# Two transformer layers with windowed and differential attention and gated feed-forward blocks

A Trainium2 kernel in Tile, and a series of changes to it. Each change is traced through the code, then its result is given.

The kernel runs six 128-row tiles, which form two sequences, through four sub-blocks: a windowed attention with sinks, a gated feed-forward block, a differential attention and a second feed-forward block. Operands are split into a float32r high part and a low part, and TensorE accumulates three products per pair in PSUM banks of the shared tag "ps". Weights stream in through `fetch` and `load` on the sync queue into a small ring, while ScalarE and VectorE split them into `whi` and `wlo` tiles. Between sub-blocks the residual rows `x` are stored to DRAM tiles `xd{i}_{t}` and read back through two "x" slots. Tile orders all of this from the tracked reads and writes, and `issue_after` fixes the issue order of certain loads.

## The inputs

The reference program's inputs, by name, type and shape:

~~~text
x_prompt: float32 [1, 256, 1024]
x_sample: float32 [1, 512, 1024]
norm_mix_pre: float32 [2, 1024]
norm_mix_post: float32 [2, 1024]
norm_ffn_pre: float32 [2, 1024]
norm_ffn_post: float32 [2, 1024]
a_w_in: float32 [1, 1024, 1536]
a_w_o: float32 [1, 1024, 1024]
a_sinks: float32 [1, 16]
b_w_in: float32 [1, 1024, 3072]
b_w_o: float32 [1, 1024, 1024]
b_lambda_q1: float32 [1, 64]
b_lambda_k1: float32 [1, 64]
b_lambda_q2: float32 [1, 64]
b_lambda_k2: float32 [1, 64]
b_subln: float32 [1, 128]
ffn_w_gate_up: float32 [2, 1024, 5632]
ffn_w_down: float32 [2, 2816, 1024]
~~~

## The kernel

This version passes the check below. Parts that the changes do not touch are left out, as marked.

~~~python
import math
from contextlib import ExitStack
import concourse.bass as bass
import concourse.tile as tile
from concourse import mybir
from concourse._compat import with_exitstack
from concourse.masks import make_identity
F32 = mybir.dt.float32
F32R = mybir.dt.float32r
BF16 = mybir.dt.bfloat16
AF = mybir.ActivationFunctionType
ALU = mybir.AluOpType
AX = mybir.AxisListType
PSUM = bass.MemoryType.PSUM
P = 128
D = 1024
KT = D // P
HD = 64
DFF = 2816
NCH = DFF // P
NPAIR = NCH // 2
DOWN = ("b11", "t1", "t2", "b22", "t3", "t4")
RING = 5
NGRP = (NPAIR + 1) // 2
RAW = {"w": 2, "y": 2, "tt": 2, "rb": 2}
AHEAD = 4
TAIL = 3
SEQS = ((0, 2), (2, 4))
NT = 6
HALF = 384
EPS = 1e-6
MASK = -3.0e38
LAMBDA_INIT = 0.8 - 0.6 * math.exp(-0.3)
def seq_of(t):
    for first, n in SEQS:
        if first <= t < first + n:
            return first, n
    raise ValueError(t)
# ... lines 39 to 58 left out
):
    nc = tc.nc
    const = ctx.enter_context(tc.tile_pool(name="const", bufs=1))
    dram = ctx.enter_context(tc.tile_pool(name="dram", bufs=1, space=bass.MemoryType.DRAM))
    xpool = ctx.enter_context(tc.tile_pool(name="xpool", bufs=2))
    wpool = ctx.enter_context(tc.tile_pool(name="wpool", bufs=6))
    gpool = ctx.enter_context(tc.tile_pool(name="gpool", bufs=1))
    hpool = ctx.enter_context(tc.tile_pool(name="hpool", bufs=1))
    scr = ctx.enter_context(tc.tile_pool(name="scr", bufs=3))
    small = ctx.enter_context(tc.tile_pool(name="small", bufs=8))
    ps = ctx.enter_context(tc.tile_pool(name="ps", bufs=8, space=PSUM))
    def bank(name):
        return ps.tile([P, 512], F32, tag="ps", name=name)
    ident = const.tile([P, P], F32, name="ident")
    make_identity(nc, ident)
    ident_r = const.tile([P, P], F32R, name="ident_r")
    nc.vector.tensor_copy(out=ident_r, in_=ident)
    ident_b = const.tile([P, P], BF16, name="ident_b")
    nc.vector.tensor_copy(out=ident_b, in_=ident)
    masks = []
    for name, step, mult in (("mask_l", 1, -1), ("mask_r", -1, 1)):
        m = const.tile([P, P], BF16, name=name)
# ... lines 81 to 86 left out
    cos_sb = const.tile([P, 4, HD], F32, name="cos_sb")
    sin_sb = const.tile([P, 4, HD], F32, name="sin_sb")
    mhalf = const.tile([P, 8], F32, name="mhalf")
    nc.vector.memset(mhalf, -0.5)
    eps_sb = const.tile([P, 2], F32, name="eps_sb")
    nc.vector.memset(eps_sb[:, 0:1], EPS)
    nc.vector.memset(eps_sb[:, 1:2], P * EPS)
    sink = const.tile([P, 16], F32, name="sink")
    nsink = const.tile([P, 16], F32, name="nsink")
    subl = const.tile([P, 1], F32, name="subl")
    nlam = const.tile([P, 1], F32, name="nlam")
    def small_inputs():
        nc.sync.dma_start(out=cos_sb, in_=cos)
        nc.sync.dma_start(out=sin_sb, in_=sin)
        nc.sync.dma_start(out=sink, in_=sinks.partition_broadcast(P))
        nc.sync.dma_start(out=subl, in_=subln.rearrange("(p o) -> p o", o=1))
        lam_in = const.tile([P, 4, HD], F32, name="lam_in")
        nc.sync.dma_start(out=lam_in, in_=lams.partition_broadcast(P))
        lam_parts.append(lam_in)
    lam_parts = []
    def small_tables():
# ... lines 108 to 110 left out
        lprod = const.tile([P, 2, HD], F32, name="lprod")
        nc.vector.tensor_tensor(out=lprod, in0=lam_in[:, 0:2, :], in1=lam_in[:, 2:4, :], op=ALU.mult)
        lsum = const.tile([P, 2], F32, name="lsum")
        nc.vector.tensor_reduce(out=lsum, in_=lprod, axis=AX.X, op=ALU.add)
        lexp = const.tile([P, 2], F32, name="lexp")
        nc.scalar.activation(out=lexp, in_=lsum, func=AF.Exp)
        nc.vector.scalar_tensor_tensor(
            out=nlam, in0=lexp[:, 1:2], scalar=-LAMBDA_INIT, in1=lexp[:, 0:1],
            op0=ALU.add, op1=ALU.subtract,
        )
    raw_src, units = [], []
    def plain(src, n):
        units.append(("plain", len(raw_src), n))
        raw_src.append((src, n, "w"))
    for gi in range(4):
        for i in range(4):
            plain(wa[gi, i], 768)
    for n2 in range(2):
        for i in range(4):
# ... lines 130 to 157 left out
    raws, parts, b22s = {}, {}, {}
    state = {"dma": 0, "split": 0, "used": 0, "w": 0, "y": 0, "tt": 0, "rb": 0}
    tpool, dpool = [None], [None]
    quarters = {"tt": [], "rb": []}
    def load(dst, src):
        with ExitStack() as after:
            if dpool[0] is not None:
                after.enter_context(tc.issue_after(state["load"].ins))
            state["load"] = nc.sync.dma_start(out=dst, in_=src)
    def fetch(upto=None):
        while state["dma"] < (len(raw_src) if upto is None else upto):
            i = state["dma"]
            src, n, home = raw_src[i]
            if upto is None and (state[home] >= RAW[home] or home in quarters and dpool[0] is None):
                break
            if RAW["w"] <= i < 4:
                raw = first.tile([P, 768], F32, name=f"wraw{i}")
            elif home == "y":
                raw = new_y(f"wraw{i}")
            elif home in quarters:
                small_one = n < 1024
                raw = dpool[0].tile(
                    [P, n], F32, tag=home + "s" * small_one, name=f"{home}{i}", bufs=1 if small_one else NPAIR // 2)
            else:
                raw = wpool.tile([P, 1024], F32, tag="wraw", name=f"wraw{i}", bufs=RAW["w"])
            if not RAW["w"] <= i < 4:
                state[home] += 1
            load(raw[:, :n], src)
            raws[i] = raw
            state["dma"] += 1
    def two_parts(hi, lo, src):
        state["raw_hi"] = nc.scalar.copy(out=hi, in_=src)
        state["raw_lo"] = nc.vector.tensor_tensor(out=lo, in0=src, in1=hi.bitcast(F32), op=ALU.subtract)
    def prepare(upto):
        while state["split"] < min(upto, len(units)):
# ... lines 193 to 196 left out
            hi = wpool.tile([P, 1024], F32R, tag="whi", name=f"whi{i}", bufs=RING)
            lo = wpool.tile([P, 1024], F32R, tag="wlo", name=f"wlo{i}", bufs=RING)
# ... lines 199 to 202 left out
            elif kind in DOWN:
                raw = raws[r][:, :n] if kind != "t4" else None
                if kind in ("b11", "t1"):
# ... lines 206 to 208 left out
                    state[home] -= 1
                tt = quarters["tt"][0] if kind not in ("b11", "b22") else None
                rb = quarters["rb"][0] if kind in ("b22", "t3") else None
                if kind in ("t1", "t2"):
                    nc.vector.tensor_tensor(out=tt, in0=raw, in1=tt, op=ALU.subtract)
                src = {"b11": raw, "b22": raw, "t3": rb}.get(kind, tt)
            else:
                g, u = (raws[j] for j in r)
                b11, b21, b12, b22 = g[:, :512], g[:, 512:], u[:, :512], u[:, 512:]
                both = xpool.tile([P, 1024], F32R, tag="x", name=f"b22{i}")
                b22s[i] = both[:, :512], both[:, 512:]
                two_parts(*b22s[i], b22)
                nc.vector.tensor_tensor(out=b11, in0=b12, in1=b11, op=ALU.subtract)
                nc.vector.tensor_tensor(out=b12, in0=b12, in1=b22, op=ALU.subtract)
                nc.vector.tensor_tensor(out=b22, in0=b22, in1=b11, op=ALU.subtract)
                nc.vector.tensor_tensor(out=b21, in0=b21, in1=b22, op=ALU.subtract)
                src = u
            with ExitStack() as after:
# ... lines 227 to 230 left out
            if kind == "b22":
                nc.vector.tensor_tensor(out=rb, in0=rb, in1=raw, op=ALU.subtract)
            elif kind == "t3":
                nc.vector.tensor_tensor(out=tt, in0=raw, in1=tt, op=ALU.subtract)
            if kind in DOWN:
                if kind in ("t1", "t2", "t3", "t4"):
# ... lines 237 to 245 left out
            if kind in ("plain", "t14", "t2", "b22", "t3"):
                for j in r if kind == "t14" else (r,):
                    raws.pop(j)
                    if not RAW["w"] <= j < 4:
                        state[raw_src[j][2]] -= 1
            fetch()
    def take(n):
        i = state["used"]
        state["used"] += n
        prepare(i + n)
        return [parts.pop(j) for j in range(i, i + n)]
    def free(n_live):
        prepare(state["used"] - n_live + RING)
    def split(hi, lo, src):
        state["hi"] = nc.scalar.copy(out=hi, in_=src)
        state["lo"] = nc.vector.tensor_tensor(out=lo, in0=src, in1=hi.bitcast(F32), op=ALU.subtract)
    def product_steps(out, pairs, start=True, stop=True, more=False):
        last = len(pairs) - 1
        def step(i):
            (ah, al), (bh, bl) = pairs[i]
            nc.tensor.matmul(out, ah, bh, start=start and i == 0, stop=False, skip_group_check=more)
            nc.tensor.matmul(out, ah, bl, start=False, stop=False, skip_group_check=more)
            nc.tensor.matmul(out, al, bh, start=False, stop=stop and i == last, skip_group_check=more)
        return [lambda i=i: step(i) for i in range(len(pairs))]
    def products(out, pairs, start=True, stop=True, more=False):
        for s in product_steps(out, pairs, start, stop, more):
            s()
# ... lines 273 to 291 left out
    def placed(a, at, b):
        out = []
        for i in range(len(b) + 1):
            out += [s for s, k in zip(a, at) if k == i] + b[i:i + 1]
        return out
    def rstd(ss, eps, name):
        w = ss.shape[1]
        r = small.tile([P, 8], F32, tag="rstd", name=f"rstd_{name}")
        state["rstd"] = nc.scalar.activation(out=r[:, :w], in_=ss, func=AF.Identity, bias=eps)
        nc.gpsimd.tensor_tensor(out=r[:, :w], in0=r[:, :w], in1=mhalf[:, :w], op=ALU.pow)
        return r[:, :w]
    def row_rstd(src, junk, name):
        ss = small.tile([P, 1], F32, tag="ss", name=f"ss_{name}")
        nc.scalar.activation(out=junk, in_=src, func=AF.Square, scale=D ** -0.5, accum_out=ss)
        return rstd(ss, eps_sb[:, 0:1], name)
    def scaled(y, src, r, g):
        state["scaled"] = nc.vector.scalar_tensor_tensor(out=y, in0=src, scalar=r, in1=g, op0=ALU.mult, op1=ALU.mult)
    def new_y(name):
        return scr.tile([P, D], F32, tag="y", name=f"y_{name}")
    def gain(src, tag, name):
        g = gpool.tile([P, D], F32, tag=tag, name=f"{tag}{name}")
        nc.sync.dma_start(out=g, in_=src.partition_broadcast(P))
        return g
    h_hi = [hpool.tile([P, KT, HALF], F32R, name=f"hhi{i}") for i in range(2)]
    h_lo = [hpool.tile([P, KT, HALF], F32R, name=f"hlo{i}") for i in range(2)]
    def htile(t, k):
        half, at = t // 3, (t % 3) * P
        return h_hi[half][:, k, at:at + P], h_lo[half][:, k, at:at + P]
    x_in = [xp[t * P:(t + 1) * P, :] if t < 2 else xs[(t - 2) * P:(t - 1) * P, :] for t in range(NT)]
    x_out = [yp[t * P:(t + 1) * P, :] if t < 2 else ys[(t - 2) * P:(t - 1) * P, :] for t in range(NT)]
    x_at = [x_in]
    for i in range(3):
        x_at.append([dram.tile([P, D], F32, name=f"xd{i}_{t}") for t in range(NT)])
    x_at.append(x_out)
    def load_x(sub, t):
        x = xpool.tile([P, D], F32, tag="x", name=f"x{sub}_{t}")
        nc.sync.dma_start(out=x, in_=x_at[sub][t])
        return x
    def transposes(src, t, name, scale=None):
        half, at = t // 3, (t % 3) * P
        def step(b):
            tp = bank(f"tp_{name}_{b}")
            for j in range(4):
                k = 4 * b + j
                nc.tensor.transpose(tp[:, j * P:(j + 1) * P], src[:, k * P:(k + 1) * P], ident)
            v = tp.rearrange("p (k n) -> p k n", k=4)
            h4 = h_hi[half][:, 4 * b:4 * b + 4, at:at + P]
            l4 = h_lo[half][:, 4 * b:4 * b + 4, at:at + P]
            if scale is None:
                split(h4, l4, v)
            else:
                nc.scalar.activation(out=h4, in_=v, func=AF.Copy, scale=scale)
                nc.vector.scalar_tensor_tensor(
                    out=l4, in0=v, scalar=scale, in1=h4.bitcast(F32), op0=ALU.mult, op1=ALU.subtract)
        return [lambda: step(0), lambda: step(1)]
    def combine(src, t, name, comb, o):
        at = (t % 3) * P
        def turn(b):
            tp = bank(f"tp_{name}_{b}")
            for j in range(4):
                k = 4 * b + j
                nc.tensor.transpose(tp[:, j * P:(j + 1) * P], src[:, k * P:(k + 1) * P], ident)
            return tp
        v4 = lambda v: v.rearrange("p (k n) -> p k n", k=4)
        into = lambda half, b: tuple(v[half][:, 4 * b:4 * b + 4, at:at + P] for v in (h_hi, h_lo))
        if t < 3:
            for b in range(2):
                tp = turn(b)
                split(*into(0, b), v4(tp))
                nc.scalar.copy(out=o[t][:, b * 512:(b + 1) * 512], in_=tp)
            return
        a11, a12 = o[t - 3][:, :512], o[t - 3][:, 512:]
        s1, a22, s3, s2 = o[t][:, :512], o[t][:, 512:], src[:, :512], src[:, 512:]
        tp1, tp0 = turn(1), turn(0)
        nc.scalar.copy(out=a22, in_=tp1)
        split(*into(1, 1), v4(tp1))
        nc.vector.tensor_tensor(out=s1, in0=tp0, in1=a22, op=ALU.add)
        nc.vector.tensor_tensor(out=s3, in0=tp0, in1=a11, op=ALU.subtract)
        nc.vector.tensor_tensor(out=s2, in0=s1, in1=a11, op=ALU.subtract)
        split(*(v[:, :, at:at + P] for v in comb["s2"]), v4(s2))
        split(*into(1, 0), v4(s3))
        split(*(v[:, :, at:at + P] for v in comb["s1"]), v4(s1))
        nc.vector.tensor_tensor(out=a12, in0=a12, in1=s2, op=ALU.subtract)
        split(*(v[:, :, at:at + P] for v in comb["s4"]), v4(a12))
    def finish(sub, t, o, ssy, x, g, comb):
        r = {}
        m, (ss, y) = o[t], ssy
        def stage_a():
            with tc.high_priority():
                r[0] = rstd(ss[:, 1:2], ss[:, 0:1], f"post{sub}_{t}")
        def stage_b():
            with tc.high_priority():
                state["add"] = nc.vector.scalar_tensor_tensor(
                    out=x, in0=m, scalar=r[0], in1=x, op0=ALU.mult, op1=ALU.add)
                if g is not None:
                    r[1] = row_rstd(x, y, f"pre{sub + 1}_{t}")
            nc.sync.dma_start(out=x_at[sub + 1][t], in_=x)
        def stage_c():
            with tc.high_priority():
                scaled(y, x, r[1], g)
        def stage_d():
            if comb is not None:
                combine(y, t, f"h{sub + 1}_{t}", comb, o)
                return
            for s in transposes(y, t, f"h{sub + 1}_{t}"):
                s()
        return [stage_a, stage_b] + ([stage_c, stage_d] if g is not None else [])
    def last_tile(sub, t, m, ssy, x, r):
        halves = [slice(0, 512), slice(512, 1024)]
        for c, q in zip(halves, (nc.sync, nc.scalar)):
            nc.vector.scalar_tensor_tensor(
                out=x[:, c], in0=m[:, c], scalar=r, in1=x[:, c], op0=ALU.mult, op1=ALU.add)
            q.dma_start(out=x_at[sub + 1][t][:, c], in_=x[:, c])
    def staged(sub, units, o, sq, g, comb=None):
        st = []
        for i, t in enumerate((0, 3, 1, 2, 4, 5) if comb is not None else range(NT)):
            x = load_x(sub, t)
            units[t][0]()
            if i >= 2 and g is not None:
                st[i - 2][2]()
            if i >= 1:
                st[i - 1][1]()
            units[t][1]()
            if i >= 2 and g is not None:
                st[i - 2][3]()
            if g is None and t == NT - 1:
                last_tile(sub, t, o[t], sq[t], x, sq["last"])
                break
            st.append(finish(sub, t, o, sq[t], x, g, comb))
            st[i][0]()
        if g is None:
            return []
        return [st[NT - 2][2], st[NT - 1][1], st[NT - 2][3], st[NT - 1][2], st[NT - 1][3]]
    def rope(ap, dst, src, n, t, name):
        pos = t - seq_of(t)[0]
        t1 = ap.tile([P, n, HD], F32, tag="rope1", name=f"r1_{name}", bufs=1)
        t2 = ap.tile([P, n, HD], F32, tag="rope2", name=f"r2_{name}", bufs=1)
        h = HD // 2
        nc.vector.tensor_tensor(
            out=t1[:, :n], in0=src, in1=cos_sb[:, pos:pos + 1, :].broadcast_to([P, n, HD]), op=ALU.mult)
        nc.vector.tensor_tensor(
            out=t2[:, :n, :h], in0=src[:, :, h:], in1=sin_sb[:, pos:pos + 1, :h].broadcast_to([P, n, h]), op=ALU.mult)
        nc.vector.tensor_tensor(
            out=t2[:, :n, h:], in0=src[:, :, :h], in1=sin_sb[:, pos:pos + 1, h:].broadcast_to([P, n, h]), op=ALU.mult)
        nc.vector.tensor_tensor(out=dst, in0=t1[:, :n], in1=t2[:, :n], op=ALU.add)
    def column_blocks(taken, width):
        return [tuple(w[:, j * width:(j + 1) * width] for w in s) for s in taken for j in range(2)]
    def out_unit(t, wk, o, n2, gp, sq, name):
        pm = bank(name)
        steps = product_steps(pm, [(htile(t, k), wk[k]) for k in range(KT)])
        if t == NT - 1:
            steps = releasing(steps, 4)
        return steps + [lambda: project_end(t, pm, o, n2, gp, sq, name)]
    def project_end(t, pm, o, n2, gp, sq, name):
            if n2 == 0:
                ss, junk = small.tile([P, 2], F32, tag="sso", name=f"ss_{name}"), o[t][:, 512:]
# ... lines 448 to 457 left out
    def mixer_a(gp, g_next, first_steps, o):
        with ExitStack() as st:
            ap = st.enter_context(tc.tile_pool(name="apool", bufs=1, side="right", reuse_waits="tile"))
            kh, kl, vv, q, wk = {}, {}, {}, {}, {}
            pending = {}
            def unit(i):
                gi, t = divmod(i, NT)
                first, n = seq_of(t)
                if t == 0:
                    wk[gi] = column_blocks(take(4), HALF)
                elif t in (2, 4):
                    free(6 - t // 2)
                pm = bank(f"pqa_{i}")
                steps = product_steps(pm[:, :HALF], [(htile(t, k), wk[gi][k]) for k in range(KT)])
                if t == NT - 1:
                    steps = releasing(steps, 4, 2)
                def end():
                    if t == first:
                        vv[gi, first] = ap.tile([P, n, HD], F32, tag=f"v{first}", name=f"va{gi}_{first}", bufs=2)
                    nc.scalar.copy(out=vv[gi, first][:, t - first], in_=pm[:, 320:384])
                    qk = ap.tile([P, 5, HD], F32, tag="qk", name=f"qk{i}", bufs=2)
                    rope(ap, qk, pm[:, :320].rearrange("p (n d) -> p n d", d=HD), 5, t, f"a{i}")
                    sp = ap.tile([P, 5, 2, HD], F32R, tag="sp", name=f"sp{i}", bufs=2)
                    nc.scalar.copy(out=sp[:, :, 0], in_=qk)
                    nc.vector.tensor_tensor(out=sp[:, :, 1], in0=qk, in1=sp.bitcast(F32)[:, :, 0], op=ALU.subtract)
                    def turn():
                        if t == first:
                            kh[gi, first] = ap.tile([P, n * P], F32R, tag=f"kh{first}", name=f"kha{gi}_{first}")
                            kl[gi, first] = ap.tile([P, n * P], F32R, tag=f"kl{first}", name=f"kla{gi}_{first}")
                        q[i] = ap.tile([P, 4, P], F32R, tag="q", name=f"qa{i}", bufs=4)
                        tq, tk = ps.tile([P, 512], F32R, tag="ps", name=f"tqa{i}"), ps.tile([P, 512], F32R, tag="ps", name=f"tka{i}")
                        at = slice((t - first) * P, (t - first + 1) * P)
                        nc.tensor.transpose(tk[:, :P], sp[:, 4].rearrange("p a d -> p (a d)"), ident_r)
                        for j in range(4):
                            nc.tensor.transpose(tq[:, j * P:(j + 1) * P], sp[:, j].rearrange("p a d -> p (a d)"), ident_r)
                        tkf = tk.bitcast(F32)
                        nc.scalar.copy(out=kh[gi, first][:HD, at], in_=tkf[:HD, :P])
                        nc.scalar.copy(out=kh[gi, first][HD:, at], in_=tkf[:HD, :P])
                        nc.scalar.copy(out=kl[gi, first][:HD, at], in_=tkf[HD:, :P])
                        nc.vector.tensor_copy(out=kl[gi, first][HD:, at], in_=tkf[HD:, :P])
                        nc.scalar.copy(out=q[i].rearrange("p h n -> p (h n)"), in_=tq.bitcast(F32))
                    pending[i] = turn
                return steps + [end]
            blocks = {}
            def score(i, j):
                gi, t = divmod(i, NT)
                first, n = seq_of(t)
                k0, k1 = max(first, t - 1), min(first + n, t + 2)
# ... lines 506 to 508 left out
                left, right = k0 < t, k1 > t + 1
                nc.tensor.matmul(s, q[i][:, j], kh[gi, first][:, keys], start=True, stop=False)
                nc.tensor.matmul(s, q[i][:, j], kl[gi, first][:, keys], start=False, stop=not (left or right))
                if left:
                    nc.tensor.matmul(s[:, :P], ident_b, masks[0], start=False, stop=not right)
                if right:
                    nc.tensor.matmul(s[:, (nk - 1) * P:], ident_b, masks[1], start=False, stop=True)
                mx = small.tile([P, 1], F32, tag="mx", name=f"mx{i}_{j}")
                nc.vector.tensor_reduce(out=mx, in_=s, axis=AX.X, op=ALU.max)
                h = gi * 4 + j
                negm = small.tile([P, 1], F32, tag="negm", name=f"negm{i}_{j}")
                nc.vector.tensor_scalar(
# ... lines 521 to 524 left out
                den = small.tile([P, 2], F32, tag="den", name=f"den{i}_{j}")
# ... lines 526 to 530 left out
            def normalize(i, j):
                e, den = blocks[i, j]
                nc.vector.tensor_tensor(out=den[:, 0:1], in0=den[:, 0:1], in1=den[:, 1:2], op=ALU.add)
                nc.vector.reciprocal(out=den[:, 0:1], in_=den[:, 0:1])
                nc.vector.tensor_scalar(out=e, in0=e, scalar1=den[:, 0:1], scalar2=None, op0=ALU.mult)
            eTs = {}
            def turn_e(i, j):
                e, _ = blocks.pop((i, j))
                nk = e.shape[1] // P
                tp = bank(f"tpe{i}_{j}")
                for c in range(nk):
                    nc.tensor.transpose(tp[:, c * P:(c + 1) * P], e[:, c * P:(c + 1) * P], ident)
                if j == 0:
                    eTs[i] = ap.tile([P, 3, 2, 2, P], F32, tag="eT", name=f"eT{i}", bufs=2)
                nc.scalar.copy(
                    out=eTs[i][:, :nk, j % 2, j // 2], in_=tp[:, :nk * P].rearrange("p (c n) -> p c n", c=nk))
            def values(i):
                gi, t = divmod(i, NT)
                first, n = seq_of(t)
                k0, k1 = max(first, t - 1), min(first + n, t + 2)
                po, eT = bank(f"poa{i}"), eTs.pop(i)
                for c in range(k1 - k0):
                    for r in range(2):
                        nc.tensor.matmul(
                            po[r * HD:(r + 1) * HD, :256], vv[gi, first][:, k0 + c - first],
                            eT[:, c, r].rearrange("p h n -> p (h n)"), start=(c == 0), stop=(c == k1 - k0 - 1))
                nc.scalar.copy(out=o[t][:, gi * 256:(gi + 1) * 256], in_=po[:, :256])
            def split_o(t):
                half, at = t // 3, (t % 3) * P
                split(h_hi[half][:, :, at:at + P], h_lo[half][:, :, at:at + P],
                      o[t].rearrange("p (k n) -> p k n", k=KT))
            LAG = 4
# ... lines 563 to 565 left out
            def item(n):
                if n < n_items:
                    score(*items[n])
                if 1 <= n <= n_items:
                    normalize(*items[n - 1])
                if 3 <= n <= n_items + 2:
                    turn_e(*items[n - 3])
# ... lines 573 to 603 left out
    def project(o, layer, sub, turn_o, gp, g_next, wk, sq, done):
        gs = ExitStack()
        gpool2 = gs.enter_context(tc.tile_pool(name=f"comb{layer}", bufs=1, side="right", reuse_waits="tile"))
        comb = {
            n: tuple(gpool2.tile([P, 4, HALF], F32R, name=f"{n}{part}_{layer}") for part in ("hi", "lo"))
            for n in ("s1", "s2", "s4")}
        for t in range(done, NT):
            if turn_o is not None and t + 1 < NT:
                for s in turn_o(t + 1):
                    s()
# ... lines 614 to 617 left out
        for t in range(NT):
            steps = []
            def half(i, t=t, steps=steps):
                if i == 0:
                    steps += out_unit(t, wk, o, 1, gp, sq, f"po{layer}_1_{t}")
                n = len(steps) // 2
                for s in (steps[:n] if i == 0 else steps[n:]):
                    s()
            units[t] = [lambda half=half: half(0), lambda half=half: half(1)]
        return staged(sub, units, o, sq, g_next, comb), comb, gpool2, gs
    def mixer_b(gp, g_next, first_steps, o):
        with ExitStack() as st:
            ap = st.enter_context(tc.tile_pool(name="bpool", bufs=1, side="right", reuse_waits="tile"))
            ssh = [ap.tile([P, 8], F32, name=f"ssh{t}") for t in range(NT)]
            kk, vv, q, wk = {}, {}, {}, {}
            pending = {}
            def unit(i):
# ... lines 635 to 643 left out
                def end():
                    if t == first:
                        vv[h, first] = ap.tile([P, n, P], F32, tag=f"v{first}", name=f"vb{h}_{first}", bufs=2)
                    nc.scalar.copy(out=vv[h, first][:, t - first], in_=pm[:, 256:384])
                    qk = ap.tile([P, 4, HD], F32, tag="qk", name=f"bqk{i}", bufs=2)
                    rope(ap, qk, pm[:, :256].rearrange("p (n d) -> p n d", d=HD), 4, t, f"b{i}")
                    sp = ap.tile([P, 4, 2, HD], F32R, tag="sp", name=f"bsp{i}", bufs=2)
                    s4 = sp.rearrange("p a b d -> p (a b) d")
                    nc.scalar.copy(out=s4[:, 0:4:3], in_=qk[:, 0:2])
                    nc.scalar.copy(out=sp[:, 2], in_=qk[:, 2:4])
                    nc.vector.tensor_tensor(
                        out=s4[:, 1:3], in0=qk[:, 0:2], in1=s4.bitcast(F32)[:, 0:4:3], op=ALU.subtract)
                    nc.vector.tensor_tensor(
                        out=sp[:, 3], in0=qk[:, 2:4], in1=sp.bitcast(F32)[:, 2], op=ALU.subtract)
                    def turn():
                        if t == first:
                            kk[h, first] = ap.tile([P, 3, n * P], F32R, tag=f"k{first}", name=f"kb{h}_{first}")
                        q[i] = ap.tile([P, 2, P], F32R, tag="q", name=f"qb{i}", bufs=5)
                        tq, tk = ps.tile([P, 512], F32R, tag="ps", name=f"tqb{i}"), ps.tile([P, 512], F32R, tag="ps", name=f"tkb{i}")
                        at = slice((t - first) * P, (t - first + 1) * P)
                        for j in range(2):
                            nc.tensor.transpose(tk[:, j * P:(j + 1) * P], sp[:, 2 + j].rearrange("p a d -> p (a d)"), ident_r)
                        for j in range(2):
                            nc.tensor.transpose(tq[:, j * P:(j + 1) * P], sp[:, j].rearrange("p a d -> p (a d)"), ident_r)
                        tkf, k3 = tk.bitcast(F32), kk[h, first]
                        nc.scalar.copy(out=k3[:, 2, at], in_=tkf[:, P:2 * P])
                        nc.scalar.copy(out=k3[:HD, 0, at], in_=tkf[:HD, :P])
                        nc.vector.tensor_copy(out=k3[HD:, 0, at], in_=tkf[:HD, :P])
                        nc.scalar.copy(out=k3[:HD, 1, at], in_=tkf[HD:, :P])
                        nc.vector.tensor_copy(out=k3[HD:, 1, at], in_=tkf[HD:, :P])
                        nc.vector.tensor_copy(out=q[i].rearrange("p h n -> p (h n)"), in_=tq.bitcast(F32)[:, :256])
                    pending[i] = turn
                return steps + [end]
            blocks = {}
            def score(i):
                h, t = divmod(i, NT)
                first, n = seq_of(t)
                den = small.tile([P, 2], F32, tag="den", name=f"bden{i}")
                es = []
                e2 = scr.tile([P, D], F32, tag="y", name=f"be{i}")
                ss = [bank(f"bsc{i}_{c}")[:, :n * P] for c in range(2)]
                for c in range(2):
                    nc.tensor.matmul(ss[c], q[i][:, c], kk[h, first][:, c], start=True, stop=False)
                for c, rows in enumerate((slice(0, HD), slice(HD, P))):
                    nc.tensor.matmul(ss[c], q[i][rows, c], kk[h, first][rows, 2], start=False, stop=True)
                for c, s in enumerate(ss):
                    mx = small.tile([P, 1], F32, tag="mx", name=f"bmx{i}_{c}")
# ... lines 691 to 697 left out
                rden = small.tile([P, 2], F32, tag="rden", name=f"rden{i}")
                nc.vector.reciprocal(out=rden, in_=den)
                rho = small.tile([P, 1], F32, tag="rho", name=f"rho{i}")
# ... lines 701 to 708 left out
            def turn_e(i):
                first, n = seq_of(i % NT)
                a, _ = blocks[i]
                tp = bank(f"tpa{i}")
                for c in range(n):
                    nc.tensor.transpose(tp[:, c * P:(c + 1) * P], a[:, c * P:(c + 1) * P], ident)
                aT = ap.tile([P, 512], F32, tag="eT", name=f"aT{i}", bufs=2)
                nc.scalar.copy(out=aT[:, :n * P], in_=tp[:, :n * P])
                aTs[i] = aT
            def values(i):
# ... lines 719 to 723 left out
                for c in range(n):
                    nc.tensor.matmul(
                        po[:, :P], aT[:, c * P:(c + 1) * P], vv[h, first][:, c],
                        start=(c == 0), stop=(c == n - 1))
                oh = o[t][:, h * P:(h + 1) * P]
                nc.scalar.activation(out=oh, in_=po[:, :P], func=AF.Copy, scale=rden[:, 0:1])
                sq = ap.tile([P, P], F32, tag="sq", name=f"sq{i}")
                nc.scalar.activation(out=sq, in_=oh, func=AF.Square, accum_out=ssh[t][:, h:h + 1])
                if h >= 6:
                    hs = slice(0, 7) if h == 6 else slice(7, 8)
                    r = rstd(ssh[t][:, hs], eps_sb[:, 1:2], f"sub{i}")
                    ov = o[t].rearrange("p (h d) -> p h d", d=P)[:, hs]
                    rb = r.rearrange("p (h o) -> p h o", o=1).broadcast_to([P, hs.stop - hs.start, P])
                    nc.gpsimd.tensor_tensor(out=ov, in0=ov, in1=rb, op=ALU.mult)
            plan = {0: ((None, 2), (None, 6)), 1: ((2 - NT, 7),), 2: ((3 - NT, 3), (4 - NT, 9)), 3: ((5 - NT, 6),), 4: ((0, 5),), 5: ((1, 5),)}
            turn_o = [transposes(o[t], t, f"o1_{t}", subl) for t in range(NT)]
# ... lines 740 to 785 left out
    def ffn(layer, later, comb, cpool, cstack, ostack, gains):
        sub = 2 * layer + 1
        at_hand = [
            dram.tile([P, 7, min(2, NPAIR - 2 * g), HALF], F32, name=f"act{layer}_{g}") for g in range(NGRP)]
# ... lines 790 to 794 left out
        def mul(banks, c, name, a, unit, part, more=False):
            if not more:
                banks[c] = bank(f"{name}{layer}_{c}")[:, :HALF]
            ah, al = a_ops[a]
            products(banks[c], [
                (tuple(v[:, part * 512 + k * P:part * 512 + (k + 1) * P] for v in unit), (ah[:, k], al[:, k]))
                for k in range(4)], not more, True, more)
        def temp(tag, c, bufs, pool=None, shape=(P, HALF)):
            return (pool or tpool[0]).tile(list(shape), F32, tag=tag, name=f"{tag}{layer}_{c}", bufs=bufs)
        def p1(c, unit):
            mul(X, c, "px", "a11", unit, 0)
            sv[c] = temp("sv", c, AHEAD + 1, cpool)
            nc.scalar.copy(out=sv[c], in_=X[c])
        def p2(c, unit):
            mul(X, c, "px", "a12", unit, 1, True)
            ga[c] = temp("ga", c, AHEAD + 1, cpool)
            nc.scalar.activation(out=ga[c], in_=X.pop(c), func=AF.Silu)
        def p6(c, unit):
            mul(Y, c, "py", "s2", unit, 1)
            u2[c] = temp("u2", c, 1)
            nc.scalar.copy(out=u2[c], in_=Y[c])
            nc.vector.tensor_tensor(out=u2[c], in0=u2[c], in1=sv[c], op=ALU.add)
        def p7(c, unit):
            mul(Y, c, "py", "s3", unit, 0, True)
            u3[c] = temp("u3", c, 1)
            nc.scalar.copy(out=u3[c], in_=Y.pop(c))
            nc.vector.tensor_tensor(out=u3[c], in0=u3[c], in1=sv.pop(c), op=ALU.add)
        def p5(c, unit):
            mul(W, c, "pw", "s1", unit, 0)
            if c % 2 == 0:
                out[c // 2] = temp("st", c, 2, shape=(P, 7, HALF))
            nc.scalar.copy(out=out[c // 2][:, 5 + c % 2], in_=W[c])
        def c22(c):
            v = out[c // 2][:, 5 + c % 2]
            nc.vector.tensor_tensor(out=v, in0=v, in1=u3[c], op=ALU.add)
        def p4(c, unit):
            mul(Z, c, "pz", "a22", unit, 1)
        def c21(c):
            u = u3.pop(c)
            nc.vector.tensor_tensor(out=u, in0=u, in1=Z.pop(c), op=ALU.add)
            nc.scalar.activation(out=u, in_=u, func=AF.Silu)
            gated(c, u)
        def gated(c, u):
            v = out[c // 2][:, 5 + c % 2]
            nc.vector.tensor_tensor(out=v, in0=v, in1=u, op=ALU.mult)
        def p3(c):
            mul(W, c, "pw", "s4", b22s.pop(u1_at[c]), 0, True)
            first_half(c)
        def first_half(c):
            u, v = u2.pop(c), out[c // 2]
            nc.vector.tensor_tensor(out=u, in0=W.pop(c), in1=u, op=ALU.add)
            nc.vector.tensor_tensor(out=v[:, 1 - c % 2], in0=u, in1=ga.pop(c), op=ALU.mult)
            if c % 2 and c < AHEAD:
                operands(c)
# ... lines 849 to 856 left out
        def kept(name, c, b):
            v = cpool.tile([P, HALF], F32, tag="sv", name=f"{name}{layer}_{c}", bufs=AHEAD + 1)
            nc.scalar.copy(out=v, in_=b)
            return v
        def q1(c, unit):
            mul(Y, c, "py", "a11", unit, 0)
            sv[c] = kept("sv", c, Y[c])
        def q2(c, unit):
            mul(X, c, "px", "a12", unit, 1)
            v = ga[c] = temp("ga", c, AHEAD + 1, cpool)
            nc.vector.tensor_tensor(out=v, in0=X.pop(c), in1=sv.pop(c), op=ALU.add)
            nc.scalar.activation(out=v, in_=v, func=AF.Silu)
        def q6(c, unit):
            mul(Y, c, "py", "s2", unit, 1, True)
            u2[c] = kept("ku", c, Y[c])
        def q5(c, unit):
            mul(W, c, "pw", "s1", unit, 0)
            sv[c] = kept("kw", c, W[c])
        def q7(c, unit):
            mul(Y, c, "py", "s3", unit, 0, True)
            u3 = kept("kv", c, Y[c])
            if c % 2 == 0:
                out[c // 2] = temp("st", c, 2, shape=(P, 7, HALF))
            nc.vector.tensor_tensor(out=out[c // 2][:, 5 + c % 2], in0=u3, in1=sv.pop(c), op=ALU.add)
        def q4(c, unit):
            mul(Y, c, "py", "a22", unit, 1, True)
            u = temp("u3", c, 1)
            nc.scalar.activation(out=u, in_=Y.pop(c), func=AF.Silu)
            gated(c, u)
            if c % 2:
                operands(c)
# ... lines 888 to 899 left out
        tpool.append(steps.enter_context(tc.tile_pool(name=f"steps{layer}", bufs=1, reuse_waits="tile")))
# ... lines 901 to 903 left out
        def take_u1(c):
            u1_at[c] = state["used"]
            return take(1)[0]
# ... lines 907 to 935 left out
        with ExitStack() as st:
            dp = st.enter_context(tc.tile_pool(name=f"down{layer}", bufs=1, reuse_waits="tile"))
            acts.pool = dpool[0] = dp
            y = [dp.tile([P, D], F32, name=f"yf{layer}_{t}") for t in range(NT)]
# ... lines 940 to 952 left out
            def half_end(t, c, src, second):
                other = left if c is right else right
                if not second:
                    sq[t] = small.tile([P, 2], F32, tag="sso", name=f"ss_{layer}_{t}"), None
# ... lines 957 to 965 left out
            def begin(t):
                x_of[t] = xpool.tile([P, D], F32, tag="x", name=f"x{sub}_{t}")
                load(x_of[t], x_at[sub][t])
            def stage(t, n):
                if t not in fin:
                    fin[t] = finish(sub, t, y, sq[t], x_of[t], g_next, None)
                if n < len(fin[t]):
                    fin[t][n]()
            def add(t, c, b):
                nc.vector.tensor_tensor(out=y[t][:, c], in0=b, in1=y[t][:, c], op=ALU.add)
            def keep(t, c, b):
                nc.scalar.copy(out=y[t][:, c], in_=b)
            def banks(name, n=3):
                return {i: bank(f"{name}{layer}_{i}") for i in range(n)}
            def one(p, g, into, first=False, last=False):
                wk = {g: take(1)[0]}
                run(p, [g], wk, range(3), into, first, last)
                acts.used(1)
                free(0)
            def whole(p, into, events):
                for g in range(NGRP):
                    one(p, g, into, p in (0, 1, 2) and g == 0, g == NGRP - 1)
                    for e in events.get(g, ()):
                        e()
            do = lambda f, *a: lambda: f(*a)
            X = banks("px2_")
            whole(0, X, {})
            V = banks("pv")
            whole(1, V, {0: [do(keep, i, left, X[i]) for i in range(3)]})
            X = None
            W = banks("pw2_")
# ... lines 997 to 1026 left out
            def last_product(i, gs, wk, first=False, last=False, parts=(0, 1)):
                if final and i == 2:
                    for k in parts:
                        run(6, gs, wk, [i], {i: V2[k]}, first, last, 256, 256 * k, False)
                else:
                    run(6, gs, wk, [i], V, False, last)
# ... lines 1033 to 1075 left out
            ss4 = small.tile([P, 4], F32, tag="ss4", name="ss4")
# ... lines 1077 to 1091 left out
    class Acts:
        def __init__(self, at_hand, layer):
            self.at, self.layer, self.n, self.done, self.pool, self.got = at_hand, layer, 0, 0, None, {}
            self.user = {}
        def slot(self, q):
            return q % 8 if q < 5 * NGRP else 4 + (q - 5 * NGRP + 2) % 4
        def prepare(self, upto, forced=True):
            total = 7 * NGRP
            while self.n < min(upto, total):
# ... lines 1101 to 1107 left out
                if q < 2:
                    raw = xpool.tile(shape, F32, tag="x", name=f"araw{name}")
                else:
                    raw = self.pool.tile(shape, F32, tag="araw", name=f"araw{name}", bufs=2)
                load(raw, self.at[g][:, p])
                if q < 2:
                    hi = scr.tile(shape, F32R, tag="y", name=f"ahi{name}")
                    lo = (xpool if q else scr).tile(shape, F32R, tag="x" if q else "y", name=f"alo{name}")
# ... lines 1116 to 1120 left out
                else:
                    hi, lo = (
                        self.pool.tile(
# ... lines 1124 to 1129 left out
        def of(self, p, g):
            self.prepare(p * NGRP + g + 1)
            return self.got[p * NGRP + g]
        def used(self, n):
            self.done += n
            self.prepare(self.done + 2 * TAIL, False)
    warm = const.tile([P, 1], F32, name="warm")
    nc.scalar.activation(out=warm, in_=mhalf[:, 0:1], func=AF.Square)
    head = ctx.enter_context(ExitStack())
    first = head.enter_context(tc.tile_pool(name="first", bufs=1))
# ... lines 1140 to 1148 left out
    def enter(t):
        x = xs_sb[t]
        y_in[t] = new_y(f"pre0_{t}")
        scaled(y_in[t], x, row_rstd(x, y_in[t], f"pre0_{t}"), g_in)
# ... lines 1153 to 1174 left out
    def rows(name):
        stack = ExitStack()
        pool = stack.enter_context(tc.tile_pool(name=name, bufs=1, reuse_waits="tile"))
        return [pool.tile([P, D], F32, name=f"{name}{t}") for t in range(NT)], stack
    def gains(i):
        post = gain(g_post[i], "gpost", str(i))
        return post, gain(g_pre[i + 1], "gpre", str(i + 1)) if i < 3 else None
# ... lines 1182 to 1197 left out
    def groups(w, n):
        return c(w.reshape(4, 2, P, n, HALF).transpose(3, 0, 2, 1, 4).reshape(n, 4, P, 2 * HALF))
# ... lines 1200 to 1205 left out
    def halves(w):
        nk = w.shape[0] // 256
        return w.reshape(nk, 2, P, 2, 512).transpose(3, 0, 2, 1, 4).reshape(2, nk, P, 1024)
# ... lines 1209 to 1225 left out
def kernel(**inputs):
# ... lines 1227 to 1231 left out
    args = [
        nc.dram_tensor(f"in_{n}", a.shape, mybir.dt.from_np(a.dtype), kind="ExternalInput").ap()
        for n, a in arrays.items()
    ]
    outs = [
        nc.dram_tensor(n, s, F32, kind="ExternalOutput").ap() for n, s in (("yp", (256, D)), ("ys", (512, D)))
# ... lines 1238 to 1244 left out
~~~

## The check

Each version is built for the chip and then run in the instruction-level simulator with its race detector on. The run must end, and the outputs must be finite and agree with the reference within bounds. A version can fail by a data race (a PSUM bank conflict among them), a semaphore race, a deadlock, NaN or inf, wrong values, a read of memory that it has not written, or a refusal by the build. The simulator fills memory that was never written with NaN and refuses most reads of bytes that still belong to an earlier tile. Tile gives a tile its slot at its first write; tiles of one tag take their slots in the order in which the code first writes them, while other ready work may be reordered; a deadlock over slots is found when the kernel is built.

## Change 1, to the kernel above

~~~diff
--- before.py
+++ after.py
@@ -385,7 +385,7 @@
                     out=x, in0=m, scalar=r[0], in1=x, op0=ALU.mult, op1=ALU.add)
                 if g is not None:
                     r[1] = row_rstd(x, y, f"pre{sub + 1}_{t}")
-            nc.sync.dma_start(out=x_at[sub + 1][t], in_=x)
+            (nc.sync if g is None else nc.gpsimd).dma_start(out=x_at[sub + 1][t], in_=x)
         def stage_c():
             with tc.high_priority():
                 scaled(y, x, r[1], g)
~~~

The store of `x` to `x_at[sub + 1][t]` in `stage_b` is issued from the GpSimd queue instead of the sync queue whenever `g` is not `None`. Two things are to be checked: whether every later load of `x_at[sub + 1][t]` waits for that store to land, and whether the store's place in the queue that also runs the `pow` of `rstd` leaves the "x" slots free of a circular wait.

`gains` returns `None` for the second gain only at i = 3, so a store sent to GpSimd writes one of the 18 tiles `dram.tile([P, D], F32, name=f"xd{i}_{t}")`. Its readers are `load(x_of[t], x_at[sub][t])` and the `nc.sync.dma_start` of `load_x`. Tile tracks these tiles, so each read waits on the store's semaphore. The Trainium skill's page "DMA: Bandwidth & Descriptors" states that a shared queue does not order two transfers and that only the full count of 16 shows that the data has landed. The order rested on that count before and rests on it now.

Tag "x" has two slots. In `staged` the load of trip i takes the slot of trip i-2, which that tile's store and `scaled` release. The store needs only the `scalar_tensor_tensor` that writes `x`. On the same engine, the `pow` of `stage_a` needs `ss`, and the `pow` of `row_rstd` needs the same `x`. The first `pow` that needs the new load depends on this store and is placed behind it. No wait leads back to the load, so the slot comes free.

Verdict: it passes the check.

Result: the version passed the check.

## Change 2, to the kernel above

This one passes the check and is taken as given; some later changes start from it.

~~~diff
--- before.py
+++ after.py
@@ -310,7 +310,7 @@
         return scr.tile([P, D], F32, tag="y", name=f"y_{name}")
     def gain(src, tag, name):
         g = gpool.tile([P, D], F32, tag=tag, name=f"{tag}{name}")
-        nc.sync.dma_start(out=g, in_=src.partition_broadcast(P))
+        load(g, src.partition_broadcast(P))
         return g
     h_hi = [hpool.tile([P, KT, HALF], F32R, name=f"hhi{i}") for i in range(2)]
     h_lo = [hpool.tile([P, KT, HALF], F32R, name=f"hlo{i}") for i in range(2)]
~~~

## Change 3, on top of change 2

~~~diff
--- before.py
+++ after.py
@@ -161,7 +161,7 @@
     quarters = {"tt": [], "rb": []}
     def load(dst, src):
         with ExitStack() as after:
-            if dpool[0] is not None:
+            if "load" in state:
                 after.enter_context(tc.issue_after(state["load"].ins))
             state["load"] = nc.sync.dma_start(out=dst, in_=src)
     def fetch(upto=None):
@@ -477,9 +477,13 @@
                     nc.scalar.copy(out=vv[gi, first][:, t - first], in_=pm[:, 320:384])
                     qk = ap.tile([P, 5, HD], F32, tag="qk", name=f"qk{i}", bufs=2)
                     rope(ap, qk, pm[:, :320].rearrange("p (n d) -> p n d", d=HD), 5, t, f"a{i}")
-                    sp = ap.tile([P, 5, 2, HD], F32R, tag="sp", name=f"sp{i}", bufs=2)
-                    nc.scalar.copy(out=sp[:, :, 0], in_=qk)
-                    nc.vector.tensor_tensor(out=sp[:, :, 1], in0=qk, in1=sp.bitcast(F32)[:, :, 0], op=ALU.subtract)
+                    sp = ap.tile([P, 6, 2, HD], F32R, tag="sp", name=f"sp{i}", bufs=2)
+                    nc.scalar.copy(out=sp[:, 0:4, 0], in_=qk[:, 0:4])
+                    nc.scalar.copy(out=sp[:, 4], in_=qk[:, 4:5].broadcast_to([P, 2, HD]))
+                    nc.vector.tensor_tensor(
+                        out=sp[:, 0:4, 1], in0=qk[:, 0:4], in1=sp.bitcast(F32)[:, 0:4, 0], op=ALU.subtract)
+                    nc.vector.tensor_tensor(
+                        out=sp[:, 5], in0=qk[:, 4:5].broadcast_to([P, 2, HD]), in1=sp.bitcast(F32)[:, 4], op=ALU.subtract)
                     def turn():
                         if t == first:
                             kh[gi, first] = ap.tile([P, n * P], F32R, tag=f"kh{first}", name=f"kha{gi}_{first}")
@@ -487,14 +491,12 @@
                         q[i] = ap.tile([P, 4, P], F32R, tag="q", name=f"qa{i}", bufs=4)
                         tq, tk = ps.tile([P, 512], F32R, tag="ps", name=f"tqa{i}"), ps.tile([P, 512], F32R, tag="ps", name=f"tka{i}")
                         at = slice((t - first) * P, (t - first + 1) * P)
-                        nc.tensor.transpose(tk[:, :P], sp[:, 4].rearrange("p a d -> p (a d)"), ident_r)
+                        for j in range(2):
+                            nc.tensor.transpose(tk[:, j * P:(j + 1) * P], sp[:, 4 + j].rearrange("p a d -> p (a d)"), ident_r)
                         for j in range(4):
                             nc.tensor.transpose(tq[:, j * P:(j + 1) * P], sp[:, j].rearrange("p a d -> p (a d)"), ident_r)
-                        tkf = tk.bitcast(F32)
-                        nc.scalar.copy(out=kh[gi, first][:HD, at], in_=tkf[:HD, :P])
-                        nc.scalar.copy(out=kh[gi, first][HD:, at], in_=tkf[:HD, :P])
-                        nc.scalar.copy(out=kl[gi, first][:HD, at], in_=tkf[HD:, :P])
-                        nc.vector.tensor_copy(out=kl[gi, first][HD:, at], in_=tkf[HD:, :P])
+                        nc.scalar.copy(out=kh[gi, first][:, at], in_=tk.bitcast(F32)[:, 0:P])
+                        nc.scalar.copy(out=kl[gi, first][:, at], in_=tk.bitcast(F32)[:, P:2 * P])
                         nc.scalar.copy(out=q[i].rearrange("p h n -> p (h n)"), in_=tq.bitcast(F32))
                     pending[i] = turn
                 return steps + [end]
@@ -647,21 +649,22 @@
                     nc.scalar.copy(out=vv[h, first][:, t - first], in_=pm[:, 256:384])
                     qk = ap.tile([P, 4, HD], F32, tag="qk", name=f"bqk{i}", bufs=2)
                     rope(ap, qk, pm[:, :256].rearrange("p (n d) -> p n d", d=HD), 4, t, f"b{i}")
-                    sp = ap.tile([P, 4, 2, HD], F32R, tag="sp", name=f"bsp{i}", bufs=2)
+                    sp = ap.tile([P, 5, 2, HD], F32R, tag="sp", name=f"bsp{i}", bufs=2)
                     s4 = sp.rearrange("p a b d -> p (a b) d")
+                    k2 = qk[:, 2:4].rearrange("p c (o d) -> p c o d", o=1).broadcast_to([P, 2, 2, HD])
                     nc.scalar.copy(out=s4[:, 0:4:3], in_=qk[:, 0:2])
-                    nc.scalar.copy(out=sp[:, 2], in_=qk[:, 2:4])
+                    nc.scalar.copy(out=sp[:, 2:4], in_=k2)
                     nc.vector.tensor_tensor(
                         out=s4[:, 1:3], in0=qk[:, 0:2], in1=s4.bitcast(F32)[:, 0:4:3], op=ALU.subtract)
                     nc.vector.tensor_tensor(
-                        out=sp[:, 3], in0=qk[:, 2:4], in1=sp.bitcast(F32)[:, 2], op=ALU.subtract)
+                        out=sp[:, 4], in0=qk[:, 2:4], in1=sp.bitcast(F32)[:, 2:4, 0], op=ALU.subtract)
                     def turn():
                         if t == first:
                             kk[h, first] = ap.tile([P, 3, n * P], F32R, tag=f"k{first}", name=f"kb{h}_{first}")
                         q[i] = ap.tile([P, 2, P], F32R, tag="q", name=f"qb{i}", bufs=5)
                         tq, tk = ps.tile([P, 512], F32R, tag="ps", name=f"tqb{i}"), ps.tile([P, 512], F32R, tag="ps", name=f"tkb{i}")
                         at = slice((t - first) * P, (t - first + 1) * P)
-                        for j in range(2):
+                        for j in range(3):
                             nc.tensor.transpose(tk[:, j * P:(j + 1) * P], sp[:, 2 + j].rearrange("p a d -> p (a d)"), ident_r)
                         for j in range(2):
                             nc.tensor.transpose(tq[:, j * P:(j + 1) * P], sp[:, j].rearrange("p a d -> p (a d)"), ident_r)
~~~

Every `load` after the first is chained behind the previous one, and both mixers lay out `sp` with duplicated key high parts and transpose one more block into `tk`. Two things are to be checked: whether `mixer_b`'s copies into `kk` take each high and low part from the `tk` block that holds it, and whether the chain through `state["load"]` closes no circular wait over slots.

In `mixer_b`, `k2` puts the first key's high part twice into `sp[:, 2]` and the second key's high part twice into `sp[:, 3]`; `sp[:, 4]` receives both low parts. `for j in range(3):` turns these rows into `tk` blocks 0, 1 and 2. The copies into `kk` are unchanged. `k3[:, 2, at]` takes `tkf[:, P:2 * P]`, which is block 1: the second key's high part on all 128 partitions, where `score` wants low parts. Plane 1 takes `tkf[HD:, :P]`, the lower half of block 0, which is the first key's high part. Block 2 is never read.

`score` multiplies both parts of query c by plane c and adds `q[i][rows, c]` times plane 2. Up to low-part products, score 0 becomes q0·k0 + q0·k1 and score 1 becomes q1·k0 + q1·k1, where q0·k0 and q1·k1 belong.

The edges through `state["load"]` all point to earlier loads and move no data. `load_x` stays outside them, so a waiting gain does not hold back those tiles. The kernel builds, runs, and computes wrong attention weights for every head of `mixer_b`.

Verdict: it gives wrong values.

Result: the version gave wrong values.

~~~text
output 0 (1, 256, 1024): relative error 3.194e-01 (under 2e-2 is asked for); farthest at (0, 53, 2): 4.279669761657715 for 0.6460447907447815
output 1 (1, 512, 1024): relative error 3.560e-01 (under 2e-2 is asked for); farthest at (0, 361, 77): 1.7650729417800903 for 6.44439697265625
~~~

## Change 4, to the kernel above

~~~diff
--- before.py
+++ after.py
@@ -477,9 +477,13 @@
                     nc.scalar.copy(out=vv[gi, first][:, t - first], in_=pm[:, 320:384])
                     qk = ap.tile([P, 5, HD], F32, tag="qk", name=f"qk{i}", bufs=2)
                     rope(ap, qk, pm[:, :320].rearrange("p (n d) -> p n d", d=HD), 5, t, f"a{i}")
-                    sp = ap.tile([P, 5, 2, HD], F32R, tag="sp", name=f"sp{i}", bufs=2)
-                    nc.scalar.copy(out=sp[:, :, 0], in_=qk)
-                    nc.vector.tensor_tensor(out=sp[:, :, 1], in0=qk, in1=sp.bitcast(F32)[:, :, 0], op=ALU.subtract)
+                    sp = ap.tile([P, 6, 2, HD], F32R, tag="sp", name=f"sp{i}", bufs=2)
+                    nc.scalar.copy(out=sp[:, 0:4, 0], in_=qk[:, 0:4])
+                    nc.scalar.copy(out=sp[:, 4], in_=qk[:, 4:5].broadcast_to([P, 2, HD]))
+                    nc.vector.tensor_tensor(
+                        out=sp[:, 0:4, 1], in0=qk[:, 0:4], in1=sp.bitcast(F32)[:, 0:4, 0], op=ALU.subtract)
+                    nc.vector.tensor_tensor(
+                        out=sp[:, 5], in0=qk[:, 4:5].broadcast_to([P, 2, HD]), in1=sp.bitcast(F32)[:, 4], op=ALU.subtract)
                     def turn():
                         if t == first:
                             kh[gi, first] = ap.tile([P, n * P], F32R, tag=f"kh{first}", name=f"kha{gi}_{first}")
~~~

In `mixer_a`, `sp` grows to six rows, with the key's high part written twice in `sp[:, 4]` and its low part twice in `sp[:, 5]`. Two things are to be checked: whether the rows `tkf[HD:, :P]` that `turn` copies into `kl` hold the key's low part, and whether the four writes of `sp` cover every element that the transposes read.

`nc.scalar.copy(out=sp[:, 4], in_=qk[:, 4:5].broadcast_to([P, 2, HD]))` writes the key's high part into both halves of row 4, and the low part goes to `sp[:, 5]`. `turn` is unchanged: for the key it transposes only `sp[:, 4]` into `tk[:, :P]`. The first 64 columns of the row land on partitions 0 to 63 and the last 64 on partitions 64 to 127. `kh` takes `tkf[:HD, :P]`, which is the high part. `kl` takes `tkf[HD:, :P]` twice, and that is now the high part again.

The four writes fill both halves of rows 0 to 3, row 4 and row 5, which is all 12 blocks of `HD`. The transposes read rows 0 to 4, so nothing unwritten is read; row 5 has no reader.

`score` accumulates `q[i][:, j]` times `kh` and then times `kl` in one bank. With both holding the high part, every logit is about twice q·k instead of q·(high + low). Subtracting the row maximum does not undo a factor of two, so the attention weights and both outputs are wrong.

Verdict: it gives wrong values.

Result: the version gave wrong values.

~~~text
output 0 (1, 256, 1024): relative error 5.902e-01 (under 2e-2 is asked for); farthest at (0, 235, 941): 4.38615608215332 for -1.762005090713501
output 1 (1, 512, 1024): relative error 6.138e-01 (under 2e-2 is asked for); farthest at (0, 88, 308): 2.352745532989502 for -4.78357458114624
~~~

## Change 5, on top of change 2

~~~diff
--- before.py
+++ after.py
@@ -161,7 +161,7 @@
     quarters = {"tt": [], "rb": []}
     def load(dst, src):
         with ExitStack() as after:
-            if dpool[0] is not None:
+            if "load" in state:
                 after.enter_context(tc.issue_after(state["load"].ins))
             state["load"] = nc.sync.dma_start(out=dst, in_=src)
     def fetch(upto=None):
@@ -477,9 +477,13 @@
                     nc.scalar.copy(out=vv[gi, first][:, t - first], in_=pm[:, 320:384])
                     qk = ap.tile([P, 5, HD], F32, tag="qk", name=f"qk{i}", bufs=2)
                     rope(ap, qk, pm[:, :320].rearrange("p (n d) -> p n d", d=HD), 5, t, f"a{i}")
-                    sp = ap.tile([P, 5, 2, HD], F32R, tag="sp", name=f"sp{i}", bufs=2)
-                    nc.scalar.copy(out=sp[:, :, 0], in_=qk)
-                    nc.vector.tensor_tensor(out=sp[:, :, 1], in0=qk, in1=sp.bitcast(F32)[:, :, 0], op=ALU.subtract)
+                    sp = ap.tile([P, 6, 2, HD], F32R, tag="sp", name=f"sp{i}", bufs=2)
+                    nc.scalar.copy(out=sp[:, 0:4, 0], in_=qk[:, 0:4])
+                    nc.scalar.copy(out=sp[:, 4], in_=qk[:, 4:5].broadcast_to([P, 2, HD]))
+                    nc.vector.tensor_tensor(
+                        out=sp[:, 0:4, 1], in0=qk[:, 0:4], in1=sp.bitcast(F32)[:, 0:4, 0], op=ALU.subtract)
+                    nc.vector.tensor_tensor(
+                        out=sp[:, 5], in0=qk[:, 4:5].broadcast_to([P, 2, HD]), in1=sp.bitcast(F32)[:, 4], op=ALU.subtract)
                     def turn():
                         if t == first:
                             kh[gi, first] = ap.tile([P, n * P], F32R, tag=f"kh{first}", name=f"kha{gi}_{first}")
@@ -647,10 +651,11 @@
                     nc.scalar.copy(out=vv[h, first][:, t - first], in_=pm[:, 256:384])
                     qk = ap.tile([P, 4, HD], F32, tag="qk", name=f"bqk{i}", bufs=2)
                     rope(ap, qk, pm[:, :256].rearrange("p (n d) -> p n d", d=HD), 4, t, f"b{i}")
-                    sp = ap.tile([P, 4, 2, HD], F32R, tag="sp", name=f"bsp{i}", bufs=2)
+                    sp = ap.tile([P, 5, 2, HD], F32R, tag="sp", name=f"bsp{i}", bufs=2)
                     s4 = sp.rearrange("p a b d -> p (a b) d")
+                    k2 = qk[:, 2:4].rearrange("p c (o d) -> p c o d", o=1).broadcast_to([P, 2, 2, HD])
                     nc.scalar.copy(out=s4[:, 0:4:3], in_=qk[:, 0:2])
-                    nc.scalar.copy(out=sp[:, 2], in_=qk[:, 2:4])
+                    nc.scalar.copy(out=sp[:, 2:4], in_=k2)
                     nc.vector.tensor_tensor(
                         out=s4[:, 1:3], in0=qk[:, 0:2], in1=s4.bitcast(F32)[:, 0:4:3], op=ALU.subtract)
                     nc.vector.tensor_tensor(
~~~

Every `load` after the first is chained behind the previous one, and the key's high parts are written twice in `sp` in both mixers. Two things are to be checked: whether `sp[:, 4]` in `mixer_a` gives `turn` the low part that it copies into `kl`, and whether `sp[:, 2]` and `sp[:, 3]` in `mixer_b` hold both keys' high and low parts as `kk` takes them.

In `mixer_a`, both halves of `sp[:, 4]` receive the key's high part, and the low part goes to `sp[:, 5]`. `turn` still transposes only `sp[:, 4]` for the key, and its copies into `kl` take `tkf[HD:, :P]`, where the second half of that row lands. `kl` therefore equals `kh`. `score` adds `q[i][:, j]` times each of them, so every logit is about twice q·k, and the softmax weights of all heads are wrong.

In `mixer_b`, `sp[:, 2]` is the first key's high part k0h twice. The line `out=sp[:, 3], in0=qk[:, 2:4], in1=sp.bitcast(F32)[:, 2], op=ALU.subtract)` then overwrites `sp[:, 3]` with k0 - k0h and k1 - k0h. Planes 0 and 1 of `kk` both become k0h, and plane 2 holds those differences. Score 0 is right. Score 1 is (q1h + q1l)·k0h + q1h·(k1 - k0h) = q1h·k1 + q1l·k0h.

This second fault leaves only a low-part product and the rounding of k1 - k0h. The doubled logits of `mixer_a` come earlier and are full-sized, so they decide the wrong values.

Verdict: it gives wrong values.

Result: the version gave wrong values.

~~~text
output 0 (1, 256, 1024): relative error 5.902e-01 (under 2e-2 is asked for); farthest at (0, 235, 941): 4.386322498321533 for -1.762005090713501
output 1 (1, 512, 1024): relative error 6.138e-01 (under 2e-2 is asked for); farthest at (0, 88, 308): 2.3525893688201904 for -4.78357458114624
~~~
